# A change to a kernel

A Trainium2 kernel in Tile for eight cores. Each change is traced through the code before it is run; then its result is given, and at the end why.

## The inputs

From the reference program:

~~~python
D_MODEL = 1024
BATCH = 1
SEQ = 256
DEPTH = 1
MEM_LEN = 256
MEM_HEADS = 4
MEM_HEAD_DIM = D_MODEL // MEM_HEADS
A_HEADS = 8
A_HEAD_DIM = 64
A_WIDTH = A_HEADS * A_HEAD_DIM
MOBA_BLOCK = 256
MOBA_TOPK = 3
B_HEADS = 4
B_QK_DIM = 64
B_V_DIM = 2 * B_QK_DIM
B_QK_WIDTH = B_HEADS * 2 * B_QK_DIM
B_WIDTH = B_HEADS * B_V_DIM
MIX_WIDTH = A_WIDTH + B_WIDTH
IN_WIDTH = 3 * A_WIDTH + 2 * B_QK_WIDTH + B_WIDTH
IN_SPLITS = [A_WIDTH, 2 * A_WIDTH, 3 * A_WIDTH, 3 * A_WIDTH + B_QK_WIDTH, 3 * A_WIDTH + 2 * B_QK_WIDTH]
N_ATT_HEADS = A_HEADS + B_HEADS
REL_BUCKETS = 32
REL_MAX_DIST = 128
D_FF = -(-8 * D_MODEL // (3 * 256)) * 256
Q_BLOCK = 128
EPS = 1e-6
NEG_INF = -1e30
kernel_name = "hybrid_moba_diffattn_parallel_heads"
_drawn_inputs = setup_float32
def setup_float32(seed: int = 0) -> dict:
    key = jax.random.key(0)
    ks = jax.random.split(key, 24)
    f32 = jnp.float32
    def w(k, shape, fan_in):
        return jax.random.normal(k, shape, f32) * (fan_in ** -0.5)
    def gain(k, shape):
        return 1.0 + 0.02 * jax.random.normal(k, shape, f32)
    return {
        "x": jax.random.normal(ks[0], (BATCH, SEQ, D_MODEL), f32),
        "mem": jax.random.normal(ks[1], (BATCH, MEM_LEN, D_MODEL), f32),
        "mix_norm_g": gain(ks[2], (DEPTH, D_MODEL)),
        "w_in": w(ks[3], (DEPTH, D_MODEL, IN_WIDTH), D_MODEL),
        "moba_out_g": gain(ks[4], (DEPTH, A_WIDTH)),
        "diff_lambda": 0.1 * jax.random.normal(ks[5], (DEPTH, 4, B_QK_DIM), f32),
        "diff_subln_g": gain(ks[6], (DEPTH, B_V_DIM)),
        "w_out": w(ks[7], (DEPTH, MIX_WIDTH, D_MODEL), MIX_WIDTH),
        "rel_bias_table": 0.5 * jax.random.normal(ks[8], (REL_BUCKETS, N_ATT_HEADS), f32),
        "cross_norm_g": gain(ks[9], (DEPTH, D_MODEL)),
        "mem_norm_g": gain(ks[10], (DEPTH, D_MODEL)),
        "w_cq": w(ks[11], (DEPTH, D_MODEL, MEM_HEADS * MEM_HEAD_DIM), D_MODEL),
        "w_ck": w(ks[12], (DEPTH, D_MODEL, MEM_HEADS * MEM_HEAD_DIM), D_MODEL),
        "w_cv": w(ks[13], (DEPTH, D_MODEL, MEM_HEADS * MEM_HEAD_DIM), D_MODEL),
        "w_co": w(ks[14], (DEPTH, MEM_HEADS * MEM_HEAD_DIM, D_MODEL), MEM_HEADS * MEM_HEAD_DIM),
        "ffn_norm_g": gain(ks[15], (DEPTH, D_MODEL)),
        "w_gate": w(ks[16], (DEPTH, D_MODEL, D_FF), D_MODEL),
        "w_up": w(ks[17], (DEPTH, D_MODEL, D_FF), D_MODEL),
        "w_down": w(ks[18], (DEPTH, D_FF, D_MODEL), D_FF),
        "final_norm_g": gain(ks[19], (D_MODEL,)),
    }
def setup_float32(seed=0):
    import zlib
    import numpy as np
    out = dict(_drawn_inputs(seed))
    spreads = {}
    factors = {'moba_out_g': 5.146,
     'diff_subln_g': 5.799,
     'cross_norm_g': 8.0,
     'mem_norm_g': 8.0,
     'ffn_norm_g': 4.955,
     'final_norm_g': 2.853}
    for name, (base, spread) in spreads.items():
        noise = np.random.default_rng([zlib.crc32(name.encode()), seed]).standard_normal(out[name].shape)
        drawn = base * np.exp(spread * noise) if base else spread * noise
        out[name] = __import__('jax').numpy.asarray(drawn.astype(out[name].dtype))
    for name, factor in factors.items():
        out[name] = (out[name] * factor).astype(out[name].dtype)
    return out
def setup_inputs():
    return {k: jnp.asarray(v).astype(jnp.bfloat16) for k, v in setup_float32(0).items()}
~~~

## The kernel

This version passes the check below.

~~~python
import math
import ml_dtypes
import numpy as np
import concourse.bass as bass
from concourse import mybir
BF = mybir.dt.bfloat16
HF = mybir.dt.float16
F32 = mybir.dt.float32
Alu = mybir.AluOpType
Act = mybir.ActivationFunctionType
AX = mybir.AxisListType
ENG = mybir.EngineType
GROUPS = [list(range(8))]
ALL = ("core_a", "core_b", "hbm")
EPS = 1e-6
NEG = -1e30
LAMBDA_INIT = 0.8 - 0.6 * math.exp(0.0)
BUCKET_STARTS = list(range(17)) + [19, 21, 24, 27, 31, 35, 40, 46, 52, 59, 67, 77, 87, 99, 113]
FF = [(0, 128), (128, 128), (256, 96)]
def input_shard_spec():
    return {
        "w_in": (None, None, "hbm"),
        "mem": (None, None, ALL),
        "mem_norm_g": (None, ALL),
        "moba_out_g": (None, ("core_a", "core_b")),
        "w_out": (None, None, ALL),
        "w_cq": (None, None, ("core_a", "core_b")),
        "w_ck": (None, None, ("core_a", "core_b")),
        "w_cv": (None, None, ("core_a", "core_b")),
        "w_co": (None, None, ALL),
        "cross_norm_g": (None, ALL),
        "ffn_norm_g": (None, ALL),
        "w_gate": (None, None, ALL),
        "w_up": (None, None, ALL),
        "w_down": (None, ALL, None),
    }
def _bucket_onehot():
    oh = np.zeros((33, 512), np.float32)
    for j in range(512):
        d = 255 - j
        if d < 0:
            oh[32, j] = 1.0
        else:
            oh[max(b for b, s in enumerate(BUCKET_STARTS) if d >= s), j] = 1.0
    return oh.astype(ml_dtypes.bfloat16)
def _row_group_ones():
    key = np.arange(128) % 16
    return (key[:, None] == key[None, :]).astype(np.float32)
def kernel(tc, ins, outs):
    nc = tc.nc
    c_onehot = nc.inline_tensor(_bucket_onehot(), name="c_onehot")
    c_rows = nc.inline_tensor(_row_group_ones(), name="c_rows")
    w_in = ins["w_in"][0].rearrange("(k p) n -> p k n", p=128)
    def kpn(name):
        return ins[name][0].rearrange("(k p) n -> p k n", p=128)
    with (
        tc.sbuf_pool(name="sb", bufs=1) as sb,
        tc.psum_pool(name="ps", bufs=1) as ps,
    ):
        def tl(shape, dt, name):
            return sb.tile(shape, dt, name=name)
        def psf(name):
            return ps.tile([128, 512], F32, name=name, tag="mm", bufs=5)
        def psm(name, dt=HF):
            return ps.tile([128, 1024], dt, name=name, tag="mm", bufs=5)
        def psr(name):
            return ps.tile([128, 512], F32, name=name, tag="tr", bufs=2)
        def psb(name, dt=HF):
            return ps.tile([128, 1024], dt, name=name, tag="tr", bufs=2)
        all1 = [tl([128, 8, 128], HF, f"all1{t}") for t in range(2)]
        sa1 = tl([128, 8, 2], F32, "sa1")
        mT = tl([128, 8, 256], HF, "mT")
        sam = tl([128, 8, 2], F32, "sam")
        all2 = tl([128, 8, 128], HF, "all2")
        sa2 = tl([128, 8, 2], F32, "sa2")
        all3 = [tl([128, 8, 128], HF, f"all3{j}") for j in range(2)]
        all4 = [tl([128, 8, 128], HF, f"all4{t}") for t in range(2)]
        sa4 = tl([128, 8, 2], F32, "sa4")
        red = [[tl([128, 8, 64], BF, f"red{t}{n}") for n in range(2)] for t in range(2)]
        fin = [tl([128, 1024], BF, "fin0")] + [tl([128, 512], BF, f"fin1{h}") for h in range(2)]
        shared = [mT, sam, *all1, sa1, all2, sa2, *all3, *all4, sa4, *red[0], *red[1], *fin]
        with (
            tc.collective(replica_groups=GROUPS, sems=19, shared_outs=[a[:] for a in shared]) as cc,
            tc.manual_schedule(engines={ENG.PE, ENG.DVE, ENG.Activation, ENG.SP, ENG.Pool}),
            nc.allow_low_precision("row statistics travel as fp16 shares"),
        ):
            body(tc, nc, cc, sb, ps, tl, psf, psb, psm, psr, ins, outs, c_onehot, c_rows, w_in, kpn,
                 mT, sam, all1, sa1, all2, sa2, all3, all4, sa4, red, fin)
def body(tc, nc, cc, sb, ps, tl, psf, psb, psm, psr, ins, outs, c_onehot, c_rows, w_in, kpn,
         mT, sam, all1, sa1, all2, sa2, all3, all4, sa4, red, fin):
    sem_no = iter(range(19))
    def gather(dst, src, rearrange=None, sizes=None, repeat="R p f -> S p R f"):
        sem = cc.sems[next(sem_no)]
        if rearrange is None:
            inc = cc.remote_dma_broadcast_einops(dst, src, remote_sem=sem, repeat=repeat, **({"sizes": sizes} if sizes else {}))
        else:
            inc = cc.remote_dma_broadcast_einops(dst, src, remote_sem=sem, rearrange=rearrange, **({"sizes": sizes} if sizes else {}))
        cc.wait_inc(sem, inc, acquire=[dst])
    def after(inst, *others):
        for o in others:
            tc.add_manual_dep(inst.ins, o.ins.name,
                              mybir.DependencyInfo(mybir.DependencyClass.Sync, mybir.DependencyReason.DATA),
                              reason="keep this load behind the exchange")
    idj = tl([128, 256], BF, "idj")
    ident, flip = idj[:, 0:128], idj[:, 128:256]
    grA = tl([8, 128], BF, "grA")
    nc.gpsimd.dma_start(out=grA[:], in_=ins["mix_norm_g"][0].rearrange("(k p) -> k p", p=128))
    nc.vector.memset(idj[:], 0.0)
    def diagonal(dst, base, step):
        nc.gpsimd.affine_select(out=dst, in_=dst, pattern=[[step, 128]], compare_op=Alu.not_equal, fill=1.0, base=base, channel_multiplier=1)
    diagonal(ident, 0, -1)
    warm = tl([128, 512], BF, "warm")
    nc.vector.memset(warm[:], 0.0)
    tabt = tl([33, 12], BF, "tabt")
    nc.vector.memset(tabt[32:33, :], NEG)
    diagonal(flip, -127, 1)
    mh = tl([128, 2], F32, "mh")
    nc.vector.memset(mh[:], -0.5)
    epst = tl([128, 1], F32, "epst")
    nc.vector.memset(epst[:], EPS)
    scr = tl([128, 4], F32, "scr")
    def preload(func, i):
        nc.scalar.activation(scr[:, i:i + 1], epst[:], func)
    def spare(name):
        return ps.tile([128, 512], F32, name=name, tag="wup", bufs=1)
    wup = [spare("wup")]
    def warmup(n, cols=512):
        for i in range(n):
            nc.tensor.matmul(wup[0][:, 0:cols], warm[:, 0:128], warm[:, 0:cols], start=True, stop=True)
    xt = [tl([128, 1024], BF, f"xt{t}") for t in range(2)]
    onehot = tl([33, 512], BF, "onehot")
    grM = tl([1, 128], BF, "grM")
    mslab = tl([128, 2, 128], BF, "mslab")
    nc.sync.dma_start(out=xt[0][:], in_=ins["x"][0, 0:128, :])
    nc.scalar.dma_start(out=xt[1][:], in_=ins["x"][0, 128:256, :])
    nc.scalar.preload_act_table_set("natural_log_exp_and_others")
    nc.scalar.dma_start(out=tabt[0:32, :], in_=ins["rel_bias_table"][:, :])
    nc.scalar.dma_start(out=onehot[:], in_=c_onehot[:, :])
    nc.gpsimd.dma_start(out=grM[:], in_=ins["mem_norm_g"][:, :])
    grB = tl([4, 128], BF, "grB")
    lamb = tl([128, 256], BF, "lamb")
    nc.gpsimd.dma_start(out=grB[0:1, :], in_=ins["cross_norm_g"][:, :])
    nc.gpsimd.dma_start(out=grB[1:2, :], in_=ins["moba_out_g"][:, :])
    nc.gpsimd.dma_start(out=grB[2:3, :], in_=ins["diff_subln_g"][:, :])
    nc.gpsimd.dma_start(out=grB[3:4, :], in_=ins["ffn_norm_g"][:, :])
    pid_s = nc.sync.partition_id()
    pair_s = pid_s // 2
    wq, wk, wv = (tl([128, 8, 128], BF, n) for n in ("wq", "wk", "wv"))
    nc.sync.dma_start(out=wq[:], in_=w_in[:, :, bass.ds(pair_s * 128, 128)])
    nc.sync.dma_start(out=wk[:], in_=w_in[:, :, bass.ds(pair_s * 128 + 512, 128)])
    nc.sync.dma_start(out=lamb[:], in_=ins["diff_lambda"].rearrange("o a b -> o (a b)").broadcast_to([128, 256]))
    nc.sync.dma_start(out=mslab[:], in_=ins["mem"][0].rearrange("(p t) f -> p t f", t=2))
    wck = tl([128, 8, 256], BF, "wck")
    nc.sync.dma_start(out=wv[:, 0:4, :], in_=w_in[:, 0:4, bass.ds(pair_s * 128 + 1024, 128)])
    pid_v = nc.vector.partition_id()
    half_v = pid_v % 2
    pid_p = nc.tensor.partition_id()
    ones_h = tl([128, 128], HF, "ones_h")
    nc.vector.memset(ones_h[:], 1.0)
    zer = tl([128, 8], F32, "zer")
    nc.vector.memset(zer[:], 0.0)
    ones_f = tl([128, 1], BF, "ones_f")
    nc.vector.memset(ones_f[:], 1.0)
    pay4 = [tl([128, 128], HF, f"pay4{t}") for t in range(2)]
    pay1 = [tl([128, 128], HF, f"pay1{t}") for t in range(2)]
    kinds = tl([128, 2], F32, "kinds")
    nc.vector.memset(kinds[:, 0:1], 0.0)
    nc.vector.memset(kinds[:, 1:2], 1.0)
    kind = tl([128, 1], F32, "kind")
    nc.vector.tensor_copy(kind[:], kinds[:, bass.ds(half_v, 1)])
    mhk = tl([128, 1], F32, "mhk")
    nc.vector.tensor_scalar(mhk[:], kind[:], -0.5, None, op0=Alu.mult)
    nkind = tl([128, 1], F32, "nkind")
    nc.vector.tensor_scalar(nkind[:], kind[:], -1.0, 1.0, op0=Alu.mult, op1=Alu.add)
    def power(dst, src, exponent, scale=1.0, bias=None):
        lg = tl([128, src.shape[1]], F32, "lg_" + dst.tensor.name)
        nc.scalar.activation(lg[:], src, Act.Ln, scale=scale, bias=0.0 if bias is None else bias)
        nc.scalar.activation(dst, lg[:], Act.Exp, scale=exponent)
    def mean_of_shares(out, sa, name, eps=EPS):
        n = sa.shape[1]
        j8 = tl([128, n], F32, name)
        nc.vector.scalar_tensor_tensor(j8[:], sa, eps / n, zer[:, 0:n], op0=Alu.add, op1=Alu.add, accum_out=out)
    warmup(2)
    warmup(1, 256)
    junk = tl([128, 1024], BF, "junk")
    junkv = tl([128, 512], F32, "junkv")
    ss1 = tl([128, 2], F32, "ss1")
    r1 = tl([128, 2], F32, "r1")
    v_r1 = tl([128, 2], F32, "v_r1")
    nc.vector.memset(v_r1[:, 0:1], EPS)
    nc.scalar.activation(junk[:], xt[0][:], Act.Square, scale=1.0 / 32, accum_out=ss1[:, 0:1])
    nc.scalar.activation(junk[:, 0:512], xt[1][:, 0:512], Act.Square, scale=1.0 / 32, accum_out=ss1[:, 1:2])
    tabx = tl([33, 2, 4, 2], BF, "tabx")
    nc.vector.tensor_copy(tabx[:, :, :, 0], tabt[:, 0:8].rearrange("b (p m) -> b m p", m=2))
    nc.vector.tensor_copy(tabx[:, :, :, 1], tabt[:, 8:12].unsqueeze(1).broadcast_to([33, 2, 4]))
    tabs = tl([33, 2], BF, "tabs")
    nc.vector.tensor_copy(tabs[:].unsqueeze(2), tabx[:].rearrange("b m p k -> b m (p k)")[:, :, bass.ds(pid_v, 1)])
    nc.vector.scalar_tensor_tensor(junkv[:], xt[1][:, 512:1024], 1.0 / 1024, xt[1][:, 512:1024], op0=Alu.mult, op1=Alu.mult, accum_out=v_r1[:, 1:2])
    nc.gpsimd.tensor_scalar(v_r1[:, 1:2], v_r1[:, 1:2], EPS, None, op0=Alu.add)
    def raw_transposes(src, tps, t, ks=range(8)):
        for k in ks:
            nc.tensor.transpose(tps[k // 4][:, (k % 4) * 256 + t * 128:(k % 4) * 256 + (t + 1) * 128],
                                src[t][:, k * 128:(k + 1) * 128], ident)
    def evac_scaled(dst, tps, g, parts):
        for eng, kk, a, b in parts:
            v_ = tps[kk][:, a * 256:b * 256].rearrange("p (k q) -> p k q", q=256)
            if eng == "v":
                nc.vector.tensor_tensor(dst[:, kk * 4 + a:kk * 4 + b, :], v_,
                                        g[:, kk * 4 + a:kk * 4 + b].unsqueeze(2).broadcast_to([128, b - a, 256]), op=Alu.mult)
            else:
                for k in range(a, b):
                    nc.scalar.activation(dst[:, kk * 4 + k, :], tps[kk][:, k * 256:(k + 1) * 256], Act.Copy,
                                         scale=g[:, kk * 4 + k:kk * 4 + k + 1])
    xT = tl([128, 8, 256], HF, "xT")
    tps = [psb(f"xtp{kk}", BF) for kk in range(2)]
    raw_transposes(xt, tps, 0)
    raw_transposes(xt, tps, 1, range(4))
    gA = tl([128, 9], F32, "gA")
    gpa = psf("gpa")
    nc.tensor.matmul(gpa[:, 0:8], grA[:], ident[0:8, 0:8], start=True, stop=True)
    nc.vector.tensor_copy(gA[:, 0:8], gpa[:, 0:8])
    raw_transposes(xt, tps, 1, range(4, 8))
    bps = psf("bps")
    for i in range(2):
        nc.tensor.matmul(bps[0:2, i * 256:(i + 1) * 256], tabs[:], onehot[:, i * 256:(i + 1) * 256], start=True, stop=True)
    brow = tl([2, 512], BF, "brow")
    paym = tl([128, 256], HF, "paym")
    ssm = tl([128, 2], F32, "ssm")
    nc.gpsimd.tensor_tensor(v_r1[:], v_r1[:], ss1[:], op=Alu.add)
    nc.gpsimd.tensor_tensor(r1[:], v_r1[:], mh[:], op=Alu.pow)
    evac_scaled(xT, tps, gA, [("v", 0, 0, 2)])
    nc.vector.tensor_copy(brow[:], bps[0:2, :])
    evac_scaled(xT, tps, gA, [("a", 1, 0, 4), ("v", 0, 2, 4)])
    bias = [tl([128, 256], BF, f"bias{m}") for m in range(2)]
    for m in range(2):
        b0 = brow[m:m + 1, 0:384]
        (nc.sync, nc.gpsimd)[m].dma_start(out=bias[m][:], in_=bass.AP(b0.tensor, b0.offset, [list(b0.ap[0]), [1, 128], [1, 256]]))
    lprod = tl([128, 2, 64], F32, "lprod")
    lv = lamb[:].rearrange("p (a b d) -> p a b d", a=2, b=2)
    nc.gpsimd.tensor_tensor(lprod[:], lv[:, :, 0, :], lv[:, :, 1, :], op=Alu.mult)
    nc.sync.dma_start(out=wv[:, 4:8, :], in_=w_in[:, 4:8, bass.ds(pair_s * 128 + 1024, 128)])
    r1dg = tl([128, 2, 128], HF, "r1dg")
    for t in range(2):
        nc.vector.tensor_scalar(r1dg[:, t, :], ident, r1[:, t:t + 1], None, op0=Alu.mult)
    ident_h = tl([128, 128], HF, "ident_h")
    nc.vector.tensor_copy(ident_h[:], ident)
    warmup(2)
    p_q = psf("p_q")
    for i, k in enumerate((0, 1, 4, 5, 6, 7, 2, 3)):
        nc.tensor.matmul(p_q[:, 0:256], wq[:, k, :], xT[:, k, :], start=(i == 0), stop=(i == 7))
    mixer = tl([128, 2, 2, 128], HF, "mixer")
    nc.scalar.activation(mixer[:, 0, 1, :], ident, Act.Copy, scale=kind[:])
    for t in range(2):
        nc.scalar.activation(junk[:, 0:128], mslab[:, t, :], Act.Square, scale=1.0 / 32, accum_out=ssm[:, t:t + 1])
    nc.gpsimd.tensor_copy(mixer[:, 0, 0, :], ident)
    p_k = psf("p_k")
    def project_keys(ks):
        for k in ks:
            nc.tensor.matmul(p_k[:, 0:256], wk[:, k, :], xT[:, k, :], start=(k == 0), stop=(k == 7))
    project_keys(range(2))
    lsum = tl([128, 2], F32, "lsum")
    nc.vector.reduce_sum(lsum[:], lprod[:], axis=AX.X)
    lexp = tl([128, 2], F32, "lexp")
    r1p = psf("r1p")
    nc.tensor.matmul(r1p[:, 0:256], ones_h[:], r1dg[:].rearrange("p t q -> p (t q)"), start=True, stop=True)
    r1b = tl([128, 256], F32, "r1b")
    nc.scalar.copy(r1b[:], r1p[:, 0:256])
    nc.scalar.activation(lexp[:], lsum[:], Act.Exp)
    nlam = tl([128, 1], F32, "nlam")
    mix = tl([128, 2], F32, "mix")
    nc.gpsimd.tensor_scalar(nlam[:], lexp[:, 1:2], LAMBDA_INIT, lexp[:, 0:1], op0=Alu.subtract, op1=Alu.subtract)
    nc.gpsimd.tensor_scalar(mix[:, 0:1], nlam[:], kind[:], None, op0=Alu.mult)
    nc.gpsimd.tensor_scalar(mix[:, 1:2], nlam[:], kind[:], nkind[:], op0=Alu.mult, op1=Alu.add)
    project_keys(range(2, 4))
    gpm = psf("gpm")
    nc.tensor.matmul(gpm[:, 0:1], grM[:], ident[0:1, 0:1], start=True, stop=True)
    gM = tl([128, 1], F32, "gM")
    nc.vector.tensor_copy(gM[:], gpm[:, 0:1])
    mtp = psm("mtp", BF)
    for t in range(2):
        nc.tensor.transpose(mtp[:, t * 128:(t + 1) * 128], mslab[:, t, :], ident)
    em = nc.scalar.activation(paym[:], mtp[:, 0:256], Act.Copy, scale=gM[:])
    for i in range(2):
        nc.scalar.activation(mixer[:, 1, i, :], ident, Act.Copy, scale=mix[:, i:i + 1])
    gather(sam[:], ssm[:])
    gather(mT[:], paym[:])
    project_keys(range(4, 8))
    nc.sync.dma_start(out=wck[:, 0:4, :], in_=kpn("w_ck")[:, 0:4, :])
    after(nc.sync.dma_start(out=wck[:, 4:8, :], in_=kpn("w_ck")[:, 4:8, :]), em)
    wo = tl([128, 8, 128], BF, "wo")
    nc.sync.dma_start(out=wo[:], in_=kpn("w_out"))
    wcv = tl([128, 8, 256], BF, "wcv")
    nc.sync.dma_start(out=wcv[:], in_=kpn("w_cv"))
    warmup(1)
    gpb = psf("gpb")
    nc.tensor.matmul(gpb[:, 0:4], grB[:], ident[0:4, 0:4], start=True, stop=True)
    qT = tl([128, 256], HF, "qT")
    for c in (slice(0, 128), slice(128, 256)):
        nc.vector.scalar_tensor_tensor(qT[:, c], p_q[:, c], 0.125, r1b[:, c], op0=Alu.mult, op1=Alu.mult)
    kT = tl([128, 256], HF, "kT")
    for c in (slice(0, 128), slice(128, 256)):
        nc.vector.tensor_tensor(kT[:, c], p_k[:, c], r1b[:, c], op=Alu.mult)
    units = [(m, t) for t in range(2) for m in range(2)]
    nmx = tl([128, 4], F32, "nmx")
    sm = tl([128, 4], F32, "sm")
    rs = tl([128, 4], F32, "rs")
    pr = tl([128, 4, 256], HF, "pr")
    dgs = tl([128, 4, 256], HF, "dgs")
    S = [psf(f"S{m}{t}") for m, t in units]
    for t in range(2):
        n = (t + 1) * 128
        for m in range(2):
            nc.tensor.matmul(S[2 * t + m][:, 0:n], qT[m * 64:(m + 1) * 64, t * 128:(t + 1) * 128], kT[m * 64:(m + 1) * 64, 0:n],
                             start=True, stop=False)
        for m in range(2):
            nc.tensor.matmul(S[2 * t + m][:, 0:n], flip, bias[m][:, 256 - n:256], start=False, stop=True)
    v = tl([128, 2, 128], HF, "v")
    p_v = psr("p_v")
    for t in range(2):
        for k in range(8):
            nc.tensor.matmul(p_v[:, t * 128:(t + 1) * 128], xT[:, k, t * 128:(t + 1) * 128], wv[:, k, :], start=(k == 0), stop=(k == 7))
    def softmax_rows(i, n):
        nc.vector.tensor_reduce(nmx[:, i:i + 1], S[i][:, 0:n], axis=AX.X, op=Alu.max, negate=True)
        nc.scalar.activation(pr[:, i, 0:n], S[i][:, 0:n], Act.Exp, bias=nmx[:, i:i + 1], accum_out=sm[:, i:i + 1])
    def mixers(t):
        nc.vector.reciprocal(rs[:, 2 * t:2 * t + 2], sm[:, 2 * t:2 * t + 2])
        for m in range(2):
            nc.vector.tensor_scalar(dgs[:, 2 * t + m, :], mixer[:, m, :, :].rearrange("p a b -> p (a b)"), rs[:, 2 * t + m:2 * t + m + 1], None, op0=Alu.mult)
    T = []
    od = []
    def outputs(t):
        o_ = psf(f"od{t}")
        for i in range(2):
            for kb in range(t + 1):
                nc.tensor.matmul(o_[:, i * 64:(i + 1) * 64], T[t][:, kb, i, :], v[:, kb, i * 64:(i + 1) * 64], start=(kb == 0), stop=(kb == t))
        od.append(o_)
    def transposed(t):
        tT = [psf(f"tT{t}{kb}") for kb in range(t + 1)]
        for m in range(2):
            if t == 1 and m == 1:
                outputs(0)
            for kb in range(t + 1):
                nc.tensor.matmul(tT[kb][:, 0:256], pr[:, 2 * t + m, kb * 128:(kb + 1) * 128], dgs[:, 2 * t + m, :],
                                 start=(m == 0), stop=(m == 1))
        T.append(tl([128, t + 1, 2, 128], HF, f"T{t}"))
        return tT
    ssd = tl([128, 2], F32, "ssd")
    rd = tl([128, 2], F32, "rd")
    vd = tl([128, 1], F32, "vd")
    odn = tl([128, 2, 128], HF, "odn")
    rdg = tl([128, 2, 128], HF, "rdg")
    def squares(t):
        nc.scalar.activation(junk[:, t * 128:(t + 1) * 128], od[t][:, 0:128], Act.Square, scale=128 ** -0.5, accum_out=ssd[:, t:t + 1])
        if t == 0:
            nc.gpsimd.tensor_tensor(vd[:], ssd[:, 0:1], epst[:], op=Alu.add)
            nc.gpsimd.tensor_tensor(rd[:, 0:1], vd[:], mhk[:], op=Alu.pow)
        else:
            power(rd[:, 1:2], ssd[:, 1:2], mhk[:], bias=epst[:])
    oT = []
    def scaled_heads(t):
        nc.vector.tensor_scalar(rdg[:, t, :], ident, rd[:, t:t + 1], None, op0=Alu.mult)
    def turned_heads(t):
        oT.append(psf(f"odT{t}"))
        nc.tensor.matmul(oT[t][:, 0:128], odn[:, t, :], rdg[:, t, :], start=True, stop=True)
    def send_heads(t):
        e = nc.vector.tensor_scalar(pay1[t][:], oT[t][:, 0:128], g_head[:], None, op0=Alu.mult)
        gather(all1[t][:], pay1[t][:])
        return e
    va = tl([128, 2], F32, "va")
    ra = tl([128, 2], F32, "ra")
    vm_ = tl([128, 2], F32, "vm_")
    rm = tl([128, 2], F32, "rm")
    radg = tl([128, 2, 128], HF, "radg")
    rmdg = tl([128, 2, 128], HF, "rmdg")
    rab = tl([128, 256], F32, "rab")
    rmb = tl([128, 256], F32, "rmb")
    kc = tl([128, 2, 256], HF, "kc")
    vc = tl([128, 2, 256], HF, "vc")
    def keys(a, b):
        for k in range(a, b):
            for j in range(2):
                nc.tensor.matmul(p_kc[j][:, 0:256], wck[:, k, j * 128:(j + 1) * 128], mT[:, k, :], start=(k == 0), stop=(k == 7))
    def mem_values(t, ks=range(8)):
        for k in ks:
            nc.tensor.matmul(p_vc[t][:, 0:256], mT[:, k, t * 128:(t + 1) * 128], wcv[:, k, :], start=(k == 0), stop=(k == 7))
    softmax_rows(0, 128)
    softmax_rows(1, 128)
    softmax_rows(2, 256)
    softmax_rows(3, 256)
    mixers(0)
    nc.scalar.activation(v[:, 0, :], p_v[:, 0:128], Act.Copy, scale=r1[:, 0:1])
    tT0 = transposed(0)
    mixers(1)
    gB = tl([128, 4], F32, "gB")
    nc.vector.tensor_copy(gB[:], gpb[:, 0:4])
    g_cross, g_ffn = gB[:, 0:1], gB[:, 3:4]
    g_head = tl([128, 1], F32, "g_head")
    g_sub = tl([128, 1], F32, "g_sub")
    nc.gpsimd.tensor_scalar(g_sub[:], gB[:, 2:3], 1.0 - LAMBDA_INIT, kind[:], op0=Alu.mult, op1=Alu.mult)
    nc.gpsimd.tensor_scalar(g_head[:], gB[:, 1:2], nkind[:], g_sub[:], op0=Alu.mult, op1=Alu.add)
    nc.scalar.copy(T[0][:].rearrange("p a b c -> p (a b c)"), tT0[0][:, 0:256])
    nc.scalar.activation(v[:, 1, :], p_v[:, 128:256], Act.Copy, scale=r1[:, 1:2])
    tT1 = transposed(1)
    nc.vector.tensor_copy(T[1][:, 0, :, :].rearrange("p b c -> p (b c)"), tT1[0][:, 0:256])
    squares(0)
    nc.scalar.copy(T[1][:, 1, :, :].rearrange("p b c -> p (b c)"), tT1[1][:, 0:256])
    nc.vector.tensor_copy(odn[:, 0, :], od[0][:, 0:128])
    nc.vector.tensor_reduce(vm_[:], sam[:].rearrange("p r t -> p t r"), axis=AX.X, op=Alu.add)
    p_kc = [psr(f"p_kc{j}") for j in range(2)]
    keys(0, 1)
    outputs(1)
    squares(1)
    power(rm[:], vm_[:], -0.5, bias=epst[:])
    scaled_heads(0)
    nc.vector.tensor_copy(odn[:, 1, :], od[1][:, 0:128])
    gather(sa1[:], ssd[:])
    keys(1, 3)
    turned_heads(0)
    e1a = send_heads(0)
    keys(3, 5)
    scaled_heads(1)
    turned_heads(1)
    keys(5, 7)
    rap = psf("rap")
    nc.vector.tensor_reduce(va[:], sa1[:, 0:8:2, :].rearrange("p h t -> p t h"), axis=AX.X, op=Alu.add)
    power(ra[:], va[:], -0.5, scale=0.25, bias=epst[:])
    keys(7, 8)
    e1 = send_heads(1)
    for t in range(2):
        nc.vector.tensor_scalar(radg[:, t, :], ident, ra[:, t:t + 1], None, op0=Alu.mult)
    for t in range(2):
        nc.vector.tensor_scalar(rmdg[:, t, :], ident, rm[:, t:t + 1], None, op0=Alu.mult)
    wcq = tl([128, 8, 256], BF, "wcq")
    after(nc.sync.dma_start(out=wcq[:], in_=kpn("w_cq")), e1)
    wg = tl([128, 8, 352], BF, "wg")
    wu = tl([128, 8, 352], BF, "wu")
    pb = [psf(f"pb{t}") for t in range(2)]
    for t in range(2):
        nc.tensor.matmul(pb[t][:, 0:128], xt[t][:, bass.ds(pid_p * 128, 128)], ident, start=True, stop=False)
    pa = [psf(f"pa{t}") for t in range(2)]
    x1T = tl([128, 2, 128], HF, "x1T")
    pay2 = tl([128, 4, 2, 128], HF, "pay2")
    pas = tl([128, 256], F32, "pas")
    def heads_out(t):
        for h in range(4):
            nc.tensor.matmul(pa[t][:, 0:128], wo[:, h, :], all1[t][:, 2 * h, :], start=(h == 0), stop=(h == 3))
        for h in range(4):
            nc.tensor.matmul(pb[t][:, 0:128], wo[:, 4 + h, :], all1[t][:, 2 * h + 1, :], start=False, stop=(h == 3))
    def scaled_part(t):
        r = slice(t * 128, (t + 1) * 128)
        nc.vector.tensor_tensor(pas[:, r], pa[t][:, 0:128], rab[:, r], op=Alu.mult)
    def whole(t):
        nc.vector.tensor_tensor(x1T[:, t, :], pas[:, t * 128:(t + 1) * 128], pb[t][:, 0:128], op=Alu.add)
    def spread_norm(t):
        r = slice(t * 128, (t + 1) * 128)
        nc.tensor.matmul(rap[:, r], ones_h[:], radg[:, t, :], start=True, stop=True)
        nc.scalar.copy(rab[:, r], rap[:, r])
    spread_norm(0)
    heads_out(0)
    spread_norm(1)
    heads_out(1)
    nc.tensor.matmul(rap[:, 256:512], ones_h[:], rmdg[:].rearrange("p t q -> p (t q)"), start=True, stop=True)
    scaled_part(0)
    whole(0)
    scaled_part(1)
    e2b = nc.scalar.activation(pay2[:, :, 0, :], x1T[:, 0, :].unsqueeze(1).broadcast_to([128, 4, 128]), Act.Copy, scale=g_cross)
    whole(1)
    e2 = nc.vector.tensor_scalar(pay2[:, :, 1, :], x1T[:, 1, :].unsqueeze(1).broadcast_to([128, 4, 128]), g_cross, None, op0=Alu.mult)
    gather(all2[:], pay2[:].rearrange("p a b q -> p (a b) q"), rearrange="R p S f -> S p R f")
    sq2 = tl([128, 2, 128], BF, "sq2")
    nc.scalar.activation(sq2[:], x1T[:], Act.Square, scale=0.5)
    nc.scalar.copy(rmb[:], rap[:, 256:512])
    p_vc = [psf(f"p_vc{t}") for t in range(2)]
    mem_values(0)
    nc.scalar.activation(vc[:, 0, :], p_vc[0][:, 0:256], Act.Copy, scale=rm[:, 0:1])
    p_sq = psf("p_sq")
    for t in range(2):
        nc.tensor.matmul(p_sq[:, t:t + 1], sq2[:, t, :], ones_f[:], start=True, stop=True)
    ss2 = tl([128, 2], F32, "ss2")
    nc.vector.tensor_copy(ss2[:], p_sq[:, 0:2])
    gather(sa2[:], ss2[:])
    nc.vector.tensor_tensor(kc[:, 0, :], p_kc[0][:, 0:256], rmb[:], op=Alu.mult)
    nc.vector.tensor_tensor(kc[:, 1, :], p_kc[1][:, 0:256], rmb[:], op=Alu.mult)
    mem_values(1, range(6))
    wco = tl([128, 4, 2, 128], BF, "wco")
    after(nc.sync.dma_start(out=wco[:], in_=ins["w_co"][0].rearrange("(h p j) n -> p h j n", p=128, j=2)), e2, e2b)
    nc.sync.dma_start(out=wg[:, 0:4, :], in_=kpn("w_gate")[:, 0:4, :])
    nc.sync.dma_start(out=wg[:, 4:8, :], in_=kpn("w_gate")[:, 4:8, :])
    for i in range(2):
        nc.sync.dma_start(out=wu[:, i * 4:(i + 1) * 4, :], in_=kpn("w_up")[:, i * 4:(i + 1) * 4, :])
    v2 = tl([128, 1], F32, "v2")
    mean_of_shares(v2[:], sa2[:, :, bass.ds(half_v, 1)].rearrange("p r o -> p (r o)"), "j82", eps=256 * EPS)
    r2s = tl([128, 1], F32, "r2s")
    qc = tl([128, 2, 128], HF, "qc")
    p_qc = [psf(f"p_qc{j}") for j in range(2)]
    for j in range(2):
        for k in range(8):
            nc.tensor.matmul(p_qc[j][:, 0:128], wcq[:, k, j * 128:(j + 1) * 128], all2[:, k, :], start=(k == 0), stop=(k == 7))
        if j == 0:
            nc.scalar.copy(qc[:, 0, :], p_qc[0][:, 0:128])
            power(r2s[:], v2[:], -0.5)
        else:
            nc.vector.tensor_copy(qc[:, 1, :], p_qc[1][:, 0:128])
    mem_values(1, range(6, 8))
    sc = psf("sc")
    for j in range(2):
        nc.tensor.matmul(sc[:, 0:256], qc[:, j, :], kc[:, j, :], start=(j == 0), stop=(j == 1))
    warmup(3)
    nc.scalar.activation(vc[:, 1, :], p_vc[1][:, 0:256], Act.Copy, scale=rm[:, 1:2])
    nmc = tl([128, 1], F32, "nmc")
    nc.vector.tensor_reduce(nmc[:], sc[:, 0:256], axis=AX.X, op=Alu.max, negate=True)
    nms = tl([128, 1], F32, "nms")
    nc.vector.tensor_tensor(nms[:], nmc[:], r2s[:], op=Alu.mult)
    pc = tl([128, 256], HF, "pc")
    smc = tl([128, 1], F32, "smc")
    nc.scalar.activation(pc[:], sc[:, 0:256], Act.Exp, bias=nms[:], scale=r2s[:], accum_out=smc[:])
    rsc = tl([128, 1], F32, "rsc")
    nc.vector.reciprocal(rsc[:], smc[:])
    dgc = tl([128, 128], HF, "dgc")
    nc.vector.tensor_scalar(dgc[:], ident, rsc[:], None, op0=Alu.mult)
    pcT = tl([128, 2, 128], HF, "pcT")
    tC = [psb(f"tC{kb}") for kb in range(2)]
    for kb in range(2):
        nc.tensor.transpose(tC[kb][:, 0:128], pc[:, kb * 128:(kb + 1) * 128], ident_h[:])
    rsp = psf("rsp")
    nc.tensor.matmul(rsp[:, 0:128], ones_h[:], dgc[:], start=True, stop=True)
    nc.scalar.copy(pcT[:, 0, :], tC[0][:, 0:128])
    nc.vector.tensor_copy(pcT[:, 1, :], tC[1][:, 0:128])
    rsb = tl([128, 128], F32, "rsb")
    nc.scalar.copy(rsb[:], rsp[:, 0:128])
    pay3 = [tl([128, 128], HF, f"pay3{j}") for j in range(2)]
    vcj = vc[:].rearrange("p t (d j) -> p t j d", j=2)
    ocs = [psf(f"oc{j}") for j in range(2)]
    e3s = []
    for j in range(2):
        for kb in range(2):
            nc.tensor.matmul(ocs[j][:, 0:128], vcj[:, kb, j, :], pcT[:, kb, :], start=(kb == 0), stop=(kb == 1))
        e3s.append(nc.vector.tensor_tensor(pay3[j][:], ocs[j][:, 0:128], rsb[:], op=Alu.mult))
        gather(all3[j][:], pay3[j][:])
    e3, e3b = e3s
    sel = tl([128, 2, 512], HF, "sel")
    nc.vector.memset(sel[:], 0.0)
    nc.vector.tensor_copy(sel[:, :, bass.ds(pid_v * 64, 64)], ident.rearrange("p (n f) -> p n f", n=2))
    preload(Act.Silu, 1)
    px2 = [psf(f"px2{t}") for t in range(2)]
    for t in range(2):
        nc.tensor.matmul(px2[t][:, 0:128], ident_h[:], x1T[:, t, :], start=True, stop=False)
    warmup(7)
    for j in range(2):
        for t in range(2):
            for h in range(4):
                nc.tensor.matmul(px2[t][:, 0:128], wco[:, h, j, :], all3[j][:, 2 * h + t, :],
                                 start=False, stop=(j == 1 and h == 3))
    x2T = tl([128, 2, 128], HF, "x2T")
    sq4 = tl([128, 2, 128], BF, "sq4")
    e4 = nc.vector.tensor_scalar(pay4[0][:], px2[0][:, 0:128], g_ffn, None, op0=Alu.mult)
    e4b = nc.scalar.activation(pay4[1][:], px2[1][:, 0:128], Act.Copy, scale=g_ffn)
    for t in range(2):
        gather(all4[t][:], pay4[t][:])
    pds = [[[psf(f"pd{t}{n}")] for n in range(2)] for t in range(2)]
    pds[1][1].append(spare("pd11b"))
    def residual(t):
        for n in range(2):
            for h, pd in enumerate(pds[t][n]):
                m = 512 // len(pds[t][n])
                nc.tensor.matmul(pd[:, 0:m], x2T[:, t, :], sel[:, n, h * m:(h + 1) * m], start=True, stop=False)
    nc.vector.tensor_copy(x2T[:, 0, :], px2[0][:, 0:128])
    nc.scalar.copy(x2T[:, 1, :], px2[1][:, 0:128])
    nc.scalar.activation(sq4[:, 1, :], px2[1][:, 0:128], Act.Square, scale=1.0 / 32)
    nc.scalar.activation(sq4[:, 0, :], px2[0][:, 0:128], Act.Square, scale=1.0 / 32)
    residual(0)
    p_s4 = psr("p_s4")
    for t in (1, 0):
        nc.tensor.matmul(p_s4[:, t:t + 1], sq4[:, t, :], ones_f[:], start=True, stop=True)
    ss4s = tl([128, 2], F32, "ss4s")
    e4c = nc.vector.tensor_copy(ss4s[:], p_s4[:, 0:2])
    gather(sa4[:], ss4s[:])
    residual(1)
    wdn = tl([128, 3, 1024], BF, "wdn")
    after(nc.sync.dma_start(out=wdn[:, 0:2, :], in_=ins["w_down"][0, 0:256, :].rearrange("(k p) n -> p k n", p=128)), e4, e4b, e4c)
    nc.sync.dma_start(out=wdn[0:96, 2, :], in_=ins["w_down"][0, 256:352, :])
    rowg = tl([128, 128], F32, "rowg")
    nc.sync.dma_start(out=rowg[:], in_=c_rows[:, :])
    g4 = tl([128, 128], BF, "g4")
    nc.sync.dma_start(out=g4[:], in_=ins["final_norm_g"].rearrange("(q f) -> q f", q=8).unsqueeze(1).broadcast_to([8, 16, 128]))
    hid = tl([128, 2, 352], BF, "hid")
    part = tl([128, 2, 2, 512], BF, "part")
    r3 = [tl([128, 1], F32, f"r3{t}") for t in range(2)]
    pgu = [[None, None], [None, None]]
    def gate_up(t, i):
        w = (wg, wu)[i]
        p = pgu[t][i] = psr(f"p{'gu'[i]}{t}")
        for k in range(8):
            nc.tensor.matmul(p[:, 0:352], all4[t][:, k, :], w[:, k, :], start=(k == 0), stop=(k == 7))
    def norm3(t):
        v3 = tl([128, 1], F32, f"v3{t}")
        mean_of_shares(v3[:], sa4[:, :, t], f"j83{t}")
        nc.gpsimd.tensor_tensor(r3[t][:], v3[:], mh[:, 0:1], op=Alu.pow)
    def act(t):
        pg, pu = pgu[t]
        sg = tl([128, 352], F32, f"sg{t}")
        nc.scalar.activation(sg[:], pg[:, 0:352], Act.Silu, scale=r3[t][:])
        nc.vector.scalar_tensor_tensor(hid[:, t, :], pu[:, 0:352], r3[t][:], sg[:], op0=Alu.mult, op1=Alu.mult)
    hTs = []
    def flip_hidden(t):
        hp = psm(f"hp{t}", BF)
        for i, (f0, fn) in enumerate(FF):
            nc.tensor.transpose(hp[0:fn, i * 128:(i + 1) * 128], hid[:, t, f0:f0 + fn], ident)
        hT = tl([128, 3, 128], BF, f"hT{t}")
        nc.vector.tensor_copy(hT[:, 0:2, :].rearrange("p a b -> p (a b)"), hp[:, 0:256])
        nc.vector.tensor_copy(hT[0:96, 2, :], hp[0:96, 256:384])
        hTs.append(hT)
    wdq = wdn[:].rearrange("p i (q n f) -> p i n q f", q=8, n=2)
    def down(t, n):
        last = t == 1 and n == 1
        for h, pd in enumerate(pds[t][n]):
            m = 512 // len(pds[t][n])
            nq = m // 64
            for i, (f0, fn) in enumerate(FF):
                nc.tensor.matmul(pd[:, 0:m].rearrange("p (q f) -> p q f", f=64), hTs[t][0:fn, i, :],
                                 wdq[0:fn, i, n, h * nq:(h + 1) * nq, :], start=False, stop=(i == 2))
            dst = part[:, t, n, h * m:(h + 1) * m]
            if n == 0 or (last and h == 0):
                nc.vector.tensor_copy(dst, pd[:, 0:m])
            else:
                nc.scalar.copy(dst, pd[:, 0:m])
        gather(red[t][n][:], part[:, t, n, :], rearrange="R (S a) (q f) -> S (q a) R f", sizes={"q": 8, "a": 16})
    norm3(0)
    gate_up(0, 0)
    gate_up(0, 1)
    act(0)
    norm3(1)
    gate_up(1, 0)
    flip_hidden(0)
    gate_up(1, 1)
    act(1)
    preload(Act.Abs_reciprocal_sqrt, 2)
    down(0, 0)
    flip_hidden(1)
    down(0, 1)
    down(1, 0)
    down(1, 1)
    ss4 = [tl([128, 1], F32, f"ss4{t}") for t in range(2)]
    r4 = [tl([128, 1], F32, f"r4{t}") for t in range(2)]
    y = [tl([128, 128], BF, f"y{t}") for t in range(2)]
    x3 = [psf(f"x3{t}") for t in range(2)]
    def fold(t, n):
        for r in range(8):
            nc.tensor.matmul(x3[t][:, n * 64:(n + 1) * 64], ident, red[t][n][:, r, :], start=(r == 0), stop=(r == 7))
    def finish(t):
        nc.scalar.activation(junk[:, 0:128], x3[t][:, 0:128], Act.Square, scale=1.0 / 32, accum_out=ss4[t][:])
        ssr = psf(f"ssr{t}")
        nc.tensor.matmul(ssr[:, 0:1], rowg[:], ss4[t][:], start=True, stop=True)
        nc.scalar.activation(r4[t][:], ssr[:, 0:1], Act.Abs_reciprocal_sqrt, bias=epst[:])
        nc.vector.scalar_tensor_tensor(y[t][:], x3[t][:, 0:128], r4[t][:], g4[:], op0=Alu.mult, op1=Alu.mult)
        pieces = [(fin[0], slice(0, 128))] if t == 0 else [(fin[1 + h], slice(h * 64, (h + 1) * 64)) for h in range(2)]
        for dst, rows in pieces:
            gather(dst[:], y[t][rows, :], repeat="R (q a) f -> S (R a) (q f)", sizes={"a": 16})
    for t in range(2):
        for n in range(2):
            fold(t, n)
        finish(t)
    nc.sync.dma_start(out=outs[0][0, 0:128, :], in_=fin[0][:])
    for h in range(2):
        nc.sync.dma_start(out=outs[0][0, 128:256, h * 512:(h + 1) * 512], in_=fin[1 + h][:])
~~~

## The check

Each version is built for the chip and then run in the instruction-level simulator with its race detector on. The run must end, and the outputs must be finite and agree with the reference within bounds. A version can fail by a data race, a semaphore race, a deadlock, NaN or inf, wrong values, a read of memory that it has not written, or a refusal by the build. The simulator fills memory that was never written with NaN and refuses most reads of bytes that still belong to an earlier tile. Tile gives a tile its slot at its first write; tiles of one tag take their slots in the order in which the code first writes them, while other ready work may be reordered; a deadlock over slots is found when the kernel is built.

## Change 1, to the kernel above

~~~diff
--- before.py
+++ after.py
@@ -80,7 +80,7 @@
         fin = [tl([128, 1024], BF, "fin0")] + [tl([128, 512], BF, f"fin1{h}") for h in range(2)]
         shared = [mT, sam, *all1, sa1, all2, sa2, *all3, *all4, sa4, *red[0], *red[1], *fin]
         with (
-            tc.collective(replica_groups=GROUPS, sems=19, shared_outs=[a[:] for a in shared]) as cc,
+            tc.collective(replica_groups=GROUPS, sems=20, shared_outs=[a[:] for a in shared]) as cc,
             tc.manual_schedule(engines={ENG.PE, ENG.DVE, ENG.Activation, ENG.SP, ENG.Pool}),
             nc.allow_low_precision("row statistics travel as fp16 shares"),
         ):
@@ -88,7 +88,7 @@
                  mT, sam, all1, sa1, all2, sa2, all3, all4, sa4, red, fin)
 def body(tc, nc, cc, sb, ps, tl, psf, psb, psm, psr, ins, outs, c_onehot, c_rows, w_in, kpn,
          mT, sam, all1, sa1, all2, sa2, all3, all4, sa4, red, fin):
-    sem_no = iter(range(19))
+    sem_no = iter(range(20))
     def gather(dst, src, rearrange=None, sizes=None, repeat="R p f -> S p R f"):
         sem = cc.sems[next(sem_no)]
         if rearrange is None:
@@ -620,11 +620,11 @@
                 nc.tensor.matmul(pd[:, 0:m].rearrange("p (q f) -> p q f", f=64), hTs[t][0:fn, i, :],
                                  wdq[0:fn, i, n, h * nq:(h + 1) * nq, :], start=False, stop=(i == 2))
             dst = part[:, t, n, h * m:(h + 1) * m]
-            if n == 0 or (last and h == 0):
+            if (t, n) == (0, 0) or (last and h == 0):
                 nc.vector.tensor_copy(dst, pd[:, 0:m])
             else:
                 nc.scalar.copy(dst, pd[:, 0:m])
-        gather(red[t][n][:], part[:, t, n, :], rearrange="R (S a) (q f) -> S (q a) R f", sizes={"q": 8, "a": 16})
+            gather(red[t][n][h * 16 * nq:(h + 1) * 16 * nq], dst, rearrange="R (S a) (q f) -> S (q a) R f", sizes={"q": nq, "a": 16})
     norm3(0)
     gate_up(0, 0)
     gate_up(0, 1)
@@ -645,8 +645,13 @@
     y = [tl([128, 128], BF, f"y{t}") for t in range(2)]
     x3 = [psf(f"x3{t}") for t in range(2)]
     def fold(t, n):
-        for r in range(8):
-            nc.tensor.matmul(x3[t][:, n * 64:(n + 1) * 64], ident, red[t][n][:, r, :], start=(r == 0), stop=(r == 7))
+        cuts = len(pds[t][n])
+        m = 128 // cuts
+        for h in range(cuts):
+            rows = slice(h * m, (h + 1) * m)
+            for r in range(8):
+                nc.tensor.matmul(x3[t][:, n * 64:(n + 1) * 64], ident[rows, :], red[t][n][rows, r, :],
+                                 start=(h == 0 and r == 0), stop=(h == cuts - 1 and r == 7))
     def finish(t):
         nc.scalar.activation(junk[:, 0:128], x3[t][:, 0:128], Act.Square, scale=1.0 / 32, accum_out=ss4[t][:])
         ssr = psf(f"ssr{t}")
~~~

### Trace

1. The hunks, in order.
 - `sems=20` in `tc.collective`: one more remote semaphore.
 - `sem_no = iter(range(20))`: the matching iterator.
 - `down`, engine choice: the vector engine now copies only (0,0) and the first half of (1,1). The copy of (1,0) moves to ScalarE.
 - `down`, gather: it moves inside the `h` loop, with source `dst`, destination `red[t][n][h*16*nq:(h+1)*16*nq]` and `q` equal to `nq`.
 - `fold`: the contraction is cut into `cuts` row ranges of `ident` and `red`, all writing `x3[t]` (tag "mm", one bank), with new start and stop conditions.

2. Semaphore count. The gathers are sam, mT, sa1, all1 twice, all2, sa2, all3 twice, all4 twice and sa4, which makes 12. The old `down` adds 4 and `finish` adds 1 + 2, giving 19. In the new `down`, `len(pds[t][n])` is 1 for (0,0), (0,1) and (1,0), and 2 for (1,1) because of `pds[1][1].append(spare("pd11b"))`. That is 5 gathers, so 12 + 5 + 3 = 20. `next(sem_no)` takes 0 to 19, each once. No semaphore is shared by two gathers, so neither half of (1,1) can satisfy the other's wait.

3. Engine choice in `down`. Trip (0,0) goes to the vector engine; (0,1) and (1,0) to ScalarE; (1,1) with h=0 to the vector engine, and with h=1 to ScalarE. ScalarE may read fp32 PSUM and write bf16 SBUF, so the moved copy is legal. Do the two engines meet in one bank? For (1,1), h=0 reads the bank of `pd11` and h=1 reads the "wup" bank, which are different banks. The copies of other blocks read their own tiles. Closed.

4. Gather shapes. For a single-piece block m = 512 and nq = 8, so the destination is rows 0:128 and the source is [128, 512]: q=8, a=16, S=8, f=64, exactly the old transfer. For (1,1), m = 256 and nq = 4. The source is [128, 256], S=8, a=16, q=4, f=64. The destination is rows 0:64 for h=0 and 64:128 for h=1, each [64, 8, 64], and (q a) = 64. Does the row meaning survive? With h=1, q=0, a=3, the row is 64 + 3 = 67; the old form had global q=4, which gives 4*16 + 3 = 67. The same. For h=0 the last row is 3*16 + 15 = 63. The two pieces cover 128 rows without overlap.

5. Could the h=0 transfer read `part` while h=1 is written? The h=0 source is columns 0:256 of `part[:, 1, 1, :]`, while ScalarE's later copy writes 256:512. The bytes are disjoint, and each gather follows the copy that produced its source. The destinations lie inside `red[1][1]`, which is listed in `shared_outs`, and each is acquired by its own `wait_inc(sem, inc, acquire=[dst])`. Both halves are therefore written before `fold` reads them. Closed.

6. `fold` with cuts = 1: m = 128, `rows` = 0:128, start at r=0 and stop at r=7. This is the old code for (0,0), (0,1) and (1,0).

7. `fold(1, 1)`: cuts = 2, m = 64. First trips: h=0, r=0..7, `ident[0:64, :]` as a stationary operand of K=64 and M=128, with `red[1][1][0:64, r, :]` of N=64. Later trips: h=1, r=0..7, `ident[64:128, :]` with `red[1][1][64:128, r, :]`. Both operands of each matmul start at the same partition, 0 or 64, which is an allowed tile row.

8. Are the values right? The h=0, r=0 matmul has start set. Its output covers all 128 partitions × columns 64:128: rows 0..63 get data and rows 64..127 get 0, because those columns of `ident[0:64]` are zero. The start clears the bits of the whole bank, but the (1,0) group in columns 0:64 is already finished and its data stays. The other 15 matmuls accumulate, and stop falls at h=1, r=7. Executed serially, the sum equals the old one.

9. Are they executed serially? A K=64 operand at partition 0 occupies array rows 0..63, and one at partition 64 occupies rows 64..127. These are two different row tiles of one tiling mode. Both write `x3[1][:, 64:128]`, the same bank and all four quadrants. The Trainium skill's page on PSUM states that two TensorE writes from different row tiles into one bank × quadrant raise a PSUM collision, seen as an error at 4 or more fp32 columns. Here there are 64 columns.

10. Does anything order h=0, r=7 before h=1, r=0? Both are on TensorE with no PE-side wait on the earlier matmul's completion. The second half's arrival is awaited through its own semaphore, but that signals the remote data, not the r=7 matmul. If the data has already landed, the wait passes at once. The TensorE page gives concurrent starts about 4 ns apart for different row groups, and completion in program order. That order protects neither the bank nor the accumulate during the overlap. Tile itself leaves two TensorE instructions to queue order, which is enough except across row tiles. So the pair is unordered.

11. Do the older split matmuls have the same form? In the scores, `qT[m * 64:(m + 1) * 64, ...]` uses row tiles 0 and 64, but m=0 goes to `S[2*t]` and m=1 to `S[2*t+1]`, which are separate banks. The following `flip` matmuls use all 128 rows. In `down`, the row ranges 0:128 and 0:96 both begin at 0. The new `fold` is therefore the one place where two row tiles share a bank.

12. The neighbour before it: `fold(1,0)` r=7 uses all 128 rows, so it overlaps the array rows of h=0, r=0 and is not a disjoint tile. Within h=0, successive matmuls use one row tile. Only the change from rows 0:64 to rows 64:128 is exposed, with `ident[64:128, :]` loadable into free array rows while r=7 is in flight.

13. Weighing. The semaphore count, the split gathers, the row mapping and the accumulate flags all close. What remains is the bank shared by two row tiles in `fold(1, 1)`, present in the program on every core with no edge to order it. The forecast is a PSUM bank conflict reported as a data race. The residual doubt is whether the detector follows row tiles; without that, the numbers would come out right.

Verdict before the run: it fails with a data race (chance of passing: 23 in 100).

### Result

The version failed with a data race.

~~~text
concourse.bass_interp.WorkerRaceCondition: Worker process crashed during simulation: 1 (exit code 1), 4 (exit code 1), 6 (exit code 1)
Worker 1 raised bass_rust.PsumBankConflict: PSUM bank conflict (core 0): PE WRITE(x31_801) and the earlier PE WRITE(x31_801) both use PSUM bank 5, partitions 0-31, and nothing orders them: the earlier instruction is PE instruction #569 and engine PE is only synchronized with PE instructions through #536. PSUM collision: two Tensor Engine matmuls from different row tiles (stationary operands at SBUF partitions 0 and 64, tiling mode 64x128) write the same PSUM bank quadrant (partitions 0-127 and 0-127) without ordering. The PE array runs different row tiles of one tiling mode concurrently; on tr [cut]
Prior Instruction I-840 :  PE Matmult out=[dt.float32@x31_801_set+64:[[512, 128], [1, 64]]] in=[dt.bfloat16@red11_115_set+448:[[512, 64], [1, 64]], dt.bfloat16@idj_124_set:[[256, 64], [1, 128]]] start_tensor_calc=False stop_tensor_calc=False tile_size=(64, 128) tile_position=(0, 0) ldweights=False  layer=timed_kernel
Current Instruction I-841 :  PE Matmult wait:S[DMAHOSTGEN1_88]>=80 out=[dt.float32@x31_801_set+64:[[512, 128], [1, 64]]] in=[dt.bfloat16@red11_115_set+32768:[[512, 64], [1, 64]], dt.bfloat16@idj_124_set+16384:[[256, 64], [1, 128]]] start_tensor_calc=False stop_tensor_calc=False tile_size=(64, 128) tile_position=(64, 0) ldweights=False  layer=timed_kernel
Prior Instruction Traceback:
File "kernel.py", line 87, in kernel
body(tc, nc, cc, sb, ps, tl, psf, psb, psm, psr, ins, outs, c_onehot, c_rows, w_in, kpn,
File "kernel.py", line 666, in body
fold(t, n)
File "kernel.py", line 653, in fold
nc.tensor.matmul(x3[t][:, n * 64:(n + 1) * 64], ident[rows, :], red[t][n][rows, r, :],
Current Instruction Traceback
~~~

## Trying a fix

Steps 9, 10 and 12 found it: I-840 is `fold(1, 1)` h=0, r=7 and I-841 is h=1, r=0, row tiles at partitions 0 and 64, both writing x31_801 in bank 5. The repair needs h=1 to occupy overlapping array rows.

~~~diff
--- before.py
+++ after.py
@@ -541,4 +541,7 @@
     sel = tl([128, 2, 512], HF, "sel")
     nc.vector.memset(sel[:], 0.0)
+    idhi = tl([128, 128], BF, "idhi")
+    nc.vector.memset(idhi[:], 0.0)
+    nc.vector.tensor_copy(idhi[64:128, :], ident[64:128, :])
     nc.vector.tensor_copy(sel[:, :, bass.ds(pid_v * 64, 64)], ident.rearrange("p (n f) -> p n f", n=2))
     preload(Act.Silu, 1)
@@ -649,7 +652,8 @@
         m = 128 // cuts
         for h in range(cuts):
-            rows = slice(h * m, (h + 1) * m)
+            rows = slice(0, (h + 1) * m)
+            pick = idhi if h else ident
             for r in range(8):
-                nc.tensor.matmul(x3[t][:, n * 64:(n + 1) * 64], ident[rows, :], red[t][n][rows, r, :],
+                nc.tensor.matmul(x3[t][:, n * 64:(n + 1) * 64], pick[rows, :], red[t][n][rows, r, :],
                                  start=(h == 0 and r == 0), stop=(h == cuts - 1 and r == 7))
     def finish(t):
~~~

The h=1 matmuls now use all 128 rows, so they share array rows with h=0, as `flip` does after the K=64 scores in the passing kernel. Rows 0:64 of `idhi` are zero, so the received first half is not counted twice. `idhi` adds 256 bytes per partition and no semaphore. The early h=0 part stays. The remaining risk is a fault in `finish` that the stop in `fold` hid. Chance of passing: 90 in 100.

The patched version passed the check.

The patched version passed but was not run on a chip. It cures the fault: the h=1 matmuls overlap the array rows of h=0, so no two disjoint row tiles write the bank. "The repair needs h=1 to occupy overlapping array rows" is too narrow, since a PSUM tile per row tile would also do. Given up is any overlap between the halves' matmuls; the split transfers and the early h=0 part stay.

## Why change 1 failed

The deciding rule is in the message and in the Trainium skill's PSUM page: different row tiles of one tiling mode must not write one bank × quadrant unordered. TensorE queue order does not supply that order. Before the change, `fold` contracted all 128 rows in a single row tile.

On hardware the fault is real if the two matmuls overlap: the PSUM page measured error 1004 for such writes at 4 or more fp32 columns, and here there are 64. This kernel itself was not run on a chip.

The trace in hindsight. The forecast was right, and steps 9 and 10 decided it. Step 12 put the exposure at the change from rows 0:64 to 64:128, which is where the message puts it.

Recounted: 12 + 5 + 3 = 20 semaphores; h=1, q=0, a=3 lands on row 67; of the 16 matmuls, 15 accumulate.

The result settles step 13's doubt, since the detector does follow row tiles. It also bears out step 10's claim that the arrival wait gives no order within PE. In the patched version the zero rows of `idhi` keep the sum unchanged while all 128 rows are contracted.

To carry over. When matmuls use different row tiles of one tiling mode, as when a contraction is split into partition ranges starting at 0 and 64, check whether they write the same PSUM bank and a common quadrant. TensorE queue order, and a wait for arriving data that does not also imply the earlier matmul's completion, do not order those two writes.
